# A change to a kernel

A Trainium2 kernel in Tile for eight cores. Each change is traced through the code before it is run; then its result is given, and at the end why.

## The inputs

From the reference program:

~~~python
D_MODEL = 2048
BATCH = 1
SEQ = 512
DEPTH = 1
HEAD_DIM = 128
N_Q_HEADS = 8
N_KV_HEADS = 2
Q_GROUP = N_Q_HEADS // N_KV_HEADS
ATTN_W = N_Q_HEADS * HEAD_DIM
KV_W = N_KV_HEADS * HEAD_DIM
Q_BLOCK = 128
ROPE_AXIS_DIM = HEAD_DIM // 2
ROPE_THETA = 10000.0
GRID_W = 64
CONV_W = D_MODEL // 2
CONV_K = 3
OFF_Q = 0
OFF_K = OFF_Q + ATTN_W
OFF_V = OFF_K + KV_W
OFF_CH = OFF_V + KV_W
OFF_CB = OFF_CH + CONV_W
OFF_CC = OFF_CB + CONV_W
OFF_GA = OFF_CC + CONV_W
OFF_GC = OFF_GA + D_MODEL
W_IN = OFF_GC + D_MODEL
PEER_HEADS = 8
PEER_N_KEYS = 128
PEER_N_EXPERTS = PEER_N_KEYS * PEER_N_KEYS
PEER_DK = 256
PEER_HALF = PEER_DK // 2
PEER_TOPK = 16
PEER_CHUNK = 128
PLE_DIM = 256
EPS = 1e-6
kernel_name = 'hybrid_gqa_shortconv_peer_encoder_block'
_drawn_inputs = setup_float32
def setup_float32(seed: int = 0) -> dict:
    key = jax.random.key(0)
    ks = jax.random.split(key, 20)
    f32 = jnp.float32
    nrm = lambda k, shape, s: jax.random.normal(k, shape, f32) * s
    gain = lambda k, shape: 1.0 + 0.05 * jax.random.normal(k, shape, f32)
    return {
        'x': nrm(ks[0], (BATCH, SEQ, D_MODEL), 1.0),
        'p': nrm(ks[1], (DEPTH, BATCH, SEQ, PLE_DIM), 1.0),
        'g_mix': gain(ks[2], (DEPTH, D_MODEL)),
        'w_in': nrm(ks[3], (DEPTH, D_MODEL, W_IN), D_MODEL ** -0.5),
        'g_q': gain(ks[4], (DEPTH, HEAD_DIM)),
        'g_k': gain(ks[5], (DEPTH, HEAD_DIM)),
        'conv_w': nrm(ks[6], (DEPTH, CONV_K, CONV_W), CONV_K ** -0.5),
        'w_attn_out': nrm(ks[7], (DEPTH, ATTN_W, D_MODEL), ATTN_W ** -0.5),
        'w_conv_out': nrm(ks[8], (DEPTH, CONV_W, D_MODEL), CONV_W ** -0.5),
        'w_out': nrm(ks[9], (DEPTH, D_MODEL, D_MODEL), D_MODEL ** -0.5),
        'g_ffn': gain(ks[10], (DEPTH, D_MODEL)),
        'w_peer_q': nrm(ks[11], (DEPTH, D_MODEL, PEER_HEADS * PEER_DK), D_MODEL ** -0.5),
        'peer_sub_keys': nrm(ks[12], (DEPTH, PEER_HEADS, 2, PEER_N_KEYS, PEER_HALF), PEER_HALF ** -0.5),
        'peer_u': nrm(ks[13], (DEPTH, PEER_N_EXPERTS, D_MODEL), D_MODEL ** -0.5),
        'peer_v': nrm(ks[14], (DEPTH, PEER_N_EXPERTS, D_MODEL), PEER_HEADS ** -0.5),
        'g_ple': gain(ks[15], (DEPTH, D_MODEL)),
        'w_ple': nrm(ks[16], (DEPTH, PLE_DIM, D_MODEL), PLE_DIM ** -0.5),
        'w_ple_gate': nrm(ks[17], (DEPTH, D_MODEL, D_MODEL), D_MODEL ** -0.5),
    }
def setup_float32(seed=0):
    import zlib
    import numpy as np
    out = dict(_drawn_inputs(seed))
    spreads = {}
    factors = {'g_q': 8.0, 'g_k': 7.56, 'g_ple': 6.606}
    for name, (base, spread) in spreads.items():
        noise = np.random.default_rng([zlib.crc32(name.encode()), seed]).standard_normal(out[name].shape)
        drawn = base * np.exp(spread * noise) if base else spread * noise
        out[name] = __import__('jax').numpy.asarray(drawn.astype(out[name].dtype))
    for name, factor in factors.items():
        out[name] = (out[name] * factor).astype(out[name].dtype)
    return out
def setup_inputs():
    return {k: jnp.asarray(v).astype(jnp.bfloat16) for k, v in setup_float32(0).items()}
~~~

## The kernel

This version passes the check below. Parts that the changes do not touch are left out, as marked.

~~~python
import contextlib
import numpy as np
import concourse.bass as bass
from concourse import mybir
from concourse.libnrt import PhysicalAddress
from concourse.replica_groups import get_dma_mask_from_physical, logical_to_physical_core_id
BF = mybir.dt.bfloat16
FP16 = mybir.dt.float16
F32 = mybir.dt.float32
U32 = mybir.dt.uint32
ALU = mybir.AluOpType
ACTF = mybir.ActivationFunctionType
AX = ("core_a", "core_b", "hbm")
GROUPS = [list(range(8))]
K = 1024
EPS = 1e-6
NWARM = 12
SEQ, D = 512, 2048
OFF_K, OFF_V, OFF_CH, OFF_CB, OFF_CC, OFF_GA, OFF_GC = 1024, 1280, 1536, 2560, 3584, 4608, 6656
def input_shard_spec():
    return {
        "p": (None, None, AX, None),
        "conv_w": (None, None, AX),
        "w_attn_out": (None, None, AX),
        "w_conv_out": (None, None, AX),
        "w_out": (None, AX, None),
        "w_peer_q": (None, None, AX),
        "peer_sub_keys": (None, AX, None, None, None),
        "peer_u": (None, AX, None),
        "peer_v": (None, AX, None),
    }
def _tables():
    inv = 10000.0 ** (-np.arange(0, 64, 2, dtype=np.float32) / 64.0)
    p = np.arange(128)
    row = np.stack([2 * i + p // 64 for i in range(4)], 1).astype(np.float32)
    ang = np.concatenate(
        [(row[:, :, None] * inv[None, None, :]).reshape(128, 128), (p % 64).astype(np.float32)[:, None] * inv[None, :]], 1
    )
    return np.concatenate([np.cos(ang), np.sin(ang)], axis=1).astype(np.float32)
def kernel(tc, ins, outs):
    nc = tc.nc
    out = outs[0]
    eye = np.concatenate([np.eye(128), np.tile(np.arange(128), (128, 1))], axis=1).astype(np.float16)
    eye_d = nc.inline_tensor(eye, name="eye")
    tab_d = nc.inline_tensor(_tables(), name="tables")
    tk = _tables().reshape(128, 2, 160)
    tabk_d = nc.inline_tensor(
        np.ascontiguousarray(
            np.stack(
                [np.concatenate([tk[:, :, 32 * i : 32 * i + 32], tk[:, :, 128:160]], 2).reshape(128, 128) for i in range(4)]
            )
        ),
        name="tablesk",
    )
    pid = nc.sync.partition_id()
    ktile = nc.sync.snap(pid % 4)
    ppid = nc.tensor.partition_id()
    ptok = nc.tensor.snap((ppid % 4) * 128)
    pslot = [nc.tensor.snap((ppid // 4) * 4 + i) for i in range(4)]
    kvo = nc.sync.snap((pid // 4) * 128)
    own = nc.sync.snap(pid * 128)
    own2 = nc.sync.snap(pid * 256)
    tok = nc.sync.snap(pid * 64)
    st = contextlib.ExitStack()
    with st:
        st.enter_context(tc.manual_schedule(engines={mybir.EngineType.PE, mybir.EngineType.SP}))
        mem = st.enter_context(tc.tile_pool(name="mem", bufs=1))
        psp = st.enter_context(tc.tile_pool(name="psp", bufs=8, space=bass.MemoryType.PSUM))
        def T(name, shape, dt, off):
            return mem.tile(shape, dt, name=name, offset=int(off))
        nps = [0]
        def P(dt=F32):
            nps[0] += 1
            n = 512 if dt == F32 else 1024
            return psp.tile([128, n], dt, name=f"ps{nps[0]}", tag="bank")
        B0 = 192 * K
        c16 = T("c16", [128, 256], FP16, 98 * K)
        tabs = T("tabs", [128, 320], F32, 96 * K)
        identb = T("identb", [128, 128], BF, B0)
        halfb = T("halfb", [128, 128], BF, B0 + 512)
        iota = T("iota", [128, 128], FP16, B0 + 768)
        onesb = T("onesb", [128, 128], BF, B0 + 1024)
        identf2 = T("identf2", [128, 128], F32, B0 + 1536)
        gv = T("gv", [128, 64], F32, B0 + 2048)
        keysT = T("keysT", [128, 2, 128], F32, B0 + 2304)
        xoT = T("xoT", [128, 16, 64], BF, B0 + 3328)
        x1 = T("x1", [128, 16, 64], F32, B0 + 5376)
        small = B0 + 9472
        epst = T("epst", [128, 1], F32, small + 800)
        nc.gpsimd.memset(epst[:], EPS)
        mhalf = T("mhalf", [128, 1], F32, small + 768)
        nc.gpsimd.memset(mhalf[:], -0.5)
        def rsqrt(dst, src, shape):
            nc.gpsimd.tensor_tensor(out=dst, in0=src, in1=mhalf[:].to_broadcast(shape), op=ALU.pow)
        gr = T("gr", [64, 128], BF, small)
        nc.vector.memset(gr[:], 0.0)
        warm = T("warm", [128, 1], F32, small + 928)
        nc.scalar.activation(out=warm[:], in_=epst[:], func=ACTF.Sqrt)
        xts = []
        w_in = ins["w_in"][0].rearrange("(k p) n -> p k n", p=128)
        wga = T("wga", [128, 16, 256], BF, 24 * K)
        def load_wga(ks):
            nc.sync.dma_start(out=wga[:, ks, :], in_=w_in[:, ks, bass.ds(own2 + OFF_GA, 256)])
        for i in range(4):
            if i == 3:
                load_wga(slice(0, 8))
            t = T(f"x{i}", [128, D], BF, 40 * K + 4 * K * i)
            nc.sync.dma_start(out=t[:], in_=ins["x"][0, 128 * i : 128 * (i + 1), :])
            xts.append(t)
            if i == 0:
                nc.sync.dma_start(out=c16[:], in_=eye_d[:, :])
            if i == 1:
                for k, nm in enumerate(("g_mix", "g_ffn", "g_ple")):
                    nc.sync.dma_start(out=gr[16 * k : 16 * k + 16, :], in_=ins[nm][0].rearrange("(a b) -> a b", b=128))
                nc.sync.dma_start(out=gr[50:53, :], in_=ins["conv_w"][0])
        def load_w(name, off, cols, base):
            t = T(name, [128, 16, cols], BF, base)
            nc.sync.dma_start(out=t[:], in_=w_in[:, :, bass.ds(off, cols)])
            return t
        load_wga(slice(8, 16))
        gqb = T("gqb", [128, 2, 128], BF, 101 * K)
        nc.sync.dma_start(out=gqb[:, 0, :], in_=ins["g_q"][0:1, :].to_broadcast([128, 128]))
        nc.sync.dma_start(out=gqb[:, 1, :], in_=ins["g_k"][0:1, :].to_broadcast([128, 128]))
        wkv = T("wkv", [128, 16, 256], BF, 0)
        for c, off in enumerate((kvo + OFF_K, kvo + OFF_V)):
            nc.sync.dma_start(out=wkv[:, :, 128 * c : 128 * (c + 1)], in_=w_in[:, :, bass.ds(off, 128)])
            if c == 0:
                tabk = T("tabk", [128, 128], F32, 109 * K)
                nc.sync.dma_start(out=tabk[:], in_=tabk_d[bass.ds(ktile, 1)].rearrange("a p f -> p (a f)"))
                nc.sync.dma_start(out=tabs[:], in_=tab_d[:, :])
        wq = load_w("wq", own, 128, 8 * K)
        wch = load_w("wch", own + OFF_CH, 128, 12 * K)
        wcc = load_w("wcc", own + OFF_CC, 128, 16 * K)
        wcb = load_w("wcb", own + OFF_CB, 128, 20 * K)
        nc.vector.memset(onesb[:], 1.0)
        identh = c16[:, 0:128]
        nc.gpsimd.tensor_copy(identb[:], identh)
        nc.gpsimd.tensor_copy(iota[:], c16[:, 128:256])
        wz = T("wz", [128, 512], BF, 144 * K)
        nc.gpsimd.memset(wz[:], 0.0)
        wps = P()
        for _ in range(NWARM):
            nc.tensor.matmul(wps[:], lhsT=wz[:, 0:128], rhs=wz[:], start=True, stop=True)
        gps = P(BF)
        nc.tensor.transpose(gps[:, 0:64], gr[:], identb[0:64, 0:64])
        identh2 = T("identh", [128, 128], FP16, B0 + 256)
        nc.gpsimd.tensor_copy(identh2[:], identh)
        nc.gpsimd.tensor_copy(identf2[:], identh)
        nc.gpsimd.tensor_scalar(out=halfb[:], in0=identh, scalar1=0.5, scalar2=None, op0=ALU.mult)
        gqk = T("gqk", [128, 2, 128], F32, 99 * K)
        gqs = T("gqs", [128, 2, 128], F32, 100 * K)
        nc.gpsimd.tensor_copy(gqk[:], gqb[:])
        gh = gqk[:].rearrange("p n (a h j) -> p (n a) h j", a=2, h=2)
        gsh = gqs[:].rearrange("p n (a h j) -> p (n a) h j", a=2, h=2)
        nc.gpsimd.tensor_scalar(out=gsh[:, :, 0, :], in0=gh[:, :, 1, :], scalar1=-1.0, scalar2=None, op0=ALU.mult)
        nc.gpsimd.tensor_copy(gsh[:, :, 1, :], gh[:, :, 0, :])
        ra = T("ra", [128, 4, 128], F32, 104 * K)
        rb = T("rb", [128, 4, 128], F32, 106 * K)
        rka = T("rka", [128, 1, 128], F32, 108 * K)
        rkb = T("rkb", [128, 1, 128], F32, 108 * K + 512)
        for dst, tb, g4, n, lo, nt in (
            (rka, tabk, gqk, 1, 0, 1), (rkb, tabk, gqs, 1, 64, 1), (ra, tabs, gqk, 0, 0, 4), (rb, tabs, gqs, 0, 160, 4),
        ):
            d5 = dst[:].rearrange("p i (a h j) -> p i a h j", a=2, h=2)
            g5 = g4[:, n, :].rearrange("p (a h j) -> p a h j", a=2, h=2)
            crow = tb[:, lo : lo + 32 * nt].rearrange("p (i j) -> p i j", j=32)
            ccol = tb[:, lo + 32 * nt : lo + 32 * nt + 32]
            for h in range(2):
                nc.gpsimd.tensor_tensor(
                    out=d5[:, :, 0, h, :], in0=crow, in1=g5[:, 0, h, :].unsqueeze(1).to_broadcast([128, nt, 32]),
                    op=ALU.mult,
                )
                nc.gpsimd.tensor_tensor(
                    out=d5[:, :, 1, h, :], in0=ccol.unsqueeze(1).to_broadcast([128, nt, 32]),
                    in1=g5[:, 1, h, :].unsqueeze(1).to_broadcast([128, nt, 32]), op=ALU.mult,
                )
        ssq = T("ssq", [128, 4, 2], F32, small + 256)
        rst = T("rst", [128, 4], F32, small + 288)
        hps = [P(FP16) for _ in range(8)]
        xns = [T(f"xn{i}", [128, D], FP16, 128 * K + 4 * K * i) for i in range(4)]
        def square(i):
            ca = 1152 if i == 3 else 1472
            nc.scalar.activation(out=xns[i][:, 0:ca], in_=xts[i][:, 0:ca], func=ACTF.Square, accum_out=ssq[:, i, 0:1])
            nc.vector.scalar_tensor_tensor(
                out=xns[i][:, ca:D], in0=xts[i][:, ca:D], scalar=1.0, in1=xts[i][:, ca:D], op0=ALU.mult, op1=ALU.mult,
                accum_out=ssq[:, i, 1:2],
            )
        def norm_stat(i):
            nc.vector.tensor_tensor(out=ssq[:, i, 0:1], in0=ssq[:, i, 0:1], in1=ssq[:, i, 1:2], op=ALU.add)
            nc.scalar.activation(
                out=ssq[:, i, 0:1], in_=ssq[:, i, 0:1], func=ACTF.Sqrt, scale=1.0 / D, bias=epst[:]
            )
        def norm_mult(i):
            nc.vector.reciprocal(rst[:, i : i + 1], ssq[:, i, 0:1])
            for cs in (slice(0, 1024), slice(1024, D)) if i == 3 else (slice(0, D),):
                nc.vector.tensor_scalar(
                    out=xns[i][:, cs], in0=xts[i][:, cs], scalar1=rst[:, i : i + 1], scalar2=None, op0=ALU.mult
                )
        def x_transposes(i):
            for dt in range(16):
                o = 256 * (dt % 4) + 128 * (i % 2)
                nc.tensor.transpose(
                    hps[4 * (i // 2) + dt // 4][:, o : o + 128], xns[i][:, 128 * dt : 128 * (dt + 1)], c16[:, 0:128]
                )
        hT = T("hT", [128, 16, 512], FP16, 144 * K)
        def h_evac(hf, on_act, dts=range(16)):
            for dt in dts:
                o = 256 * (dt % 4)
                src = hps[4 * hf + dt // 4][:, o : o + 256]
                dst = hT[:, dt, 256 * hf : 256 * hf + 256]
                if dt in on_act:
                    nc.scalar.activation(out=dst, in_=src, func=ACTF.Copy, scale=gv[:, dt : dt + 1])
                else:
                    nc.vector.tensor_scalar(out=dst, in0=src, scalar1=gv[:, dt : dt + 1], scalar2=None, op0=ALU.mult)
        def zhalf(ps, w, c0, hf):
            for dt in (0, 4, 1, 5, 2, 6, 3, 7, 8, 12, 9, 13, 10, 14, 11, 15):
                nc.tensor.matmul(
                    ps[:, 256 * hf : 256 * hf + 256], lhsT=w[:, dt, c0 : c0 + 128],
                    rhs=hT[:, dt, 256 * hf : 256 * hf + 256], start=(hf == 0 and dt == 0), stop=(dt == 15),
                    skip_group_check=True,
                )
        early = tc.manual_schedule(engines={mybir.EngineType.DVE, mybir.EngineType.Activation})
        early.__enter__()
        square(0)
        norm_stat(0)
        square(1)
        norm_mult(0)
        x_transposes(0)
        norm_stat(1)
        nc.vector.tensor_copy(gv[:], gps[:, 0:64])
        norm_mult(1)
        square(2)
        x_transposes(1)
        nc.vector.tensor_tensor(out=ssq[:, 2, 0:1], in0=ssq[:, 2, 0:1], in1=ssq[:, 2, 1:2], op=ALU.add)
        h_evac(0, (0,), (0, 4, 5))
        nc.scalar.activation(
            out=ssq[:, 2, 0:1], in_=ssq[:, 2, 0:1], func=ACTF.Sqrt, scale=1.0 / D, bias=epst[:]
        )
        h_evac(0, (1, 2, 3, 8, 9, 10, 11), (1, 2, 3, 6, 7, 8, 9, 10, 11, 12, 13, 14, 15))
        norm_mult(2)
        gap = [P(), P()]
        zhalf(gap[0], wga, 0, 0)
        square(3)
        norm_stat(3)
        norm_mult(3)
        zhalf(gap[1], wga, 128, 0)
        x_transposes(2)
        x_transposes(3)
        h_evac(1, (0, 1, 2, 3, 8, 9, 10, 11), (0, 4, 1, 5, 2, 6, 3, 7, 8, 12, 9, 13, 10, 14, 11, 15))
        zhalf(gap[0], wga, 0, 1)
        zhalf(gap[1], wga, 128, 1)
        early.__exit__(None, None, None)
        identh = identh2
        def zcol(w, c0=0):
            ps = P()
            for dt in range(16):
                nc.tensor.matmul(
                    ps[:], lhsT=w[:, dt, c0 : c0 + 128], rhs=hT[:, dt, :], start=(dt == 0), stop=(dt == 15)
                )
            return ps
        def gate_tanh(nm, pss, off):
            res = []
            for ct, ps in enumerate(pss):
                sg = T(f"sg{nm}{ct}", [128, 512], F32, off + 2 * K * ct)
                nc.scalar.activation(out=sg[:], in_=ps[:], func=ACTF.Tanh, scale=0.5)
                res.append(sg)
            return res
        def evac(i, dst, src):
            if i % 2 == 0:
                nc.scalar.copy(dst, src)
            else:
                nc.vector.tensor_copy(dst, src)
        u_in = ins["peer_u"][0].rearrange("(i j) d -> i j d", j=128)
        UN = [40]
        un, uT = [], []
        def load_un(e):
            t = T(f"un{e}", [128, D], BF, UN[e] * K)
            nc.sync.dma_start(out=t[:], in_=u_in[e])
            un.append(t)
        def transpose_un():
            e = len(uT)
            ut = T(f"uT{e}", [128, 16, 128], BF, 64 * K + 4 * K * e)
            for hh in range(2):
                ps = P(BF)
                for j in range(8):
                    dt = 8 * hh + j
                    nc.tensor.transpose(ps[:, 128 * j : 128 * (j + 1)], un[e][:, 128 * dt : 128 * (dt + 1)], identb[:])
                evac(0 if e else hh, ut[:, 8 * hh : 8 * hh + 8, :].rearrange("p a b -> p (a b)"), ps[:])
            uT.append(ut)
        qq = T("qq", [128, 4, 128], FP16, 116 * K)
        qkT = T("qkT", [128, 2, 512], FP16, 114 * K)
        qst = T("qst", [128, 5, 2], F32, small + 832)
        kvs = T("kvs", [128, 256], BF, 101 * K + 512)
        kva = T("kva", [128, 8, 256], BF, 160 * K)
        def norm_rope(ps, n, s0, sq, qn, t1, t2, a_tab, b_tab, dst):
            for k in range(n):
                nc.scalar.activation(
                    out=sq[:, k, :], in_=ps[:, 128 * k : 128 * k + 128], func=ACTF.Square,
                    accum_out=qst[:, s0 + k, 0:1],
                )
            nc.scalar.activation(
                out=qst[:, s0 : s0 + n, 0], in_=qst[:, s0 : s0 + n, 0], func=ACTF.Sqrt, scale=1.0 / 128.0, bias=epst[:]
            )
            nc.vector.reciprocal(qst[:, s0 : s0 + n, 1], qst[:, s0 : s0 + n, 0])
            for k in range(n):
                nc.vector.tensor_scalar(
                    out=qn[:, k, :], in0=ps[:, 128 * k : 128 * k + 128], scalar1=qst[:, s0 + k, 1:2], scalar2=None,
                    op0=ALU.mult,
                )
            nc.gpsimd.tensor_tensor(out=t1[:], in0=qn[:], in1=a_tab, op=ALU.mult)
            qnh = qn[:].rearrange("p n (a h j) -> p (n a) h j", a=2, h=2)
            t2h = t2[:].rearrange("p n (a h j) -> p (n a) h j", a=2, h=2)
            rbh = b_tab.rearrange("p n (a h j) -> p (n a) h j", a=2, h=2)
            for h in range(2):
                nc.vector.tensor_tensor(
                    out=t2h[:, :, h, :], in0=qnh[:, :, 1 - h, :], in1=rbh[:, :, h, :], op=ALU.mult
                )
            nc.vector.tensor_tensor(out=dst, in0=t1[:], in1=t2[:], op=ALU.add)
        kvp = P()
        for dt in range(16):
            nc.tensor.matmul(
                kvp[:, 0:256], lhsT=hT[:, dt, bass.ds(ptok, 128)], rhs=wkv[:, dt, :], start=(dt == 0), stop=(dt == 15)
            )
        nc.scalar.copy(kvs[:, 128:256], kvp[:, 128:256])
        norm_rope(
            kvp, 1, 4, T("ksq", [128, 1, 128], F32, 119 * K), T("kn", [128, 1, 128], F32, 119 * K + 512),
            T("kt1", [128, 1, 128], F32, 117 * K), T("kt2", [128, 1, 128], F32, 117 * K + 512), rka[:], rkb[:],
            kvs[:, 0:128].bitcast(FP16).unsqueeze(1),
        )
        with tc.collective(replica_groups=GROUPS, shared_outs=[kva[:]], sems=1) as cc:
# ... lines 331 to 347 left out
        for hh in range(2):
            ps = P()
            for k in range(2):
                i = 2 * hh + k
                for dt in range(16):
                    nc.tensor.matmul(
                        ps[:, 128 * k : 128 * k + 128], lhsT=hT[:, dt, 128 * i : 128 * (i + 1)], rhs=wq[:, dt, :],
                        start=(k == 0 and dt == 0), stop=(dt == 15), skip_group_check=True,
                    )
            norm_rope(
# ... lines 358 to 360 left out
            )
        sga = gate_tanh("a", gap, 120 * K)
        load_un(0)
        scale = float(128.0**-0.5)
        chs = T("chs", [128, 512], F32, 50 * K)
        cu = T("cu", [128, 520], F32, 172 * K)
# ... lines 367 to 372 left out
        def softmax(i):
            sp = P()
            nc.tensor.matmul(sp[:], lhsT=qkT[:, 0, 128 * i : 128 * (i + 1)], rhs=qkT[:, 1, :], start=True, stop=True)
            mx = T(f"mx{i}", [128, 4], F32, small + 320 + 32 * i)
            nc.vector.tensor_reduce(out=mx[:, 0:1], in_=sp[:], axis=mybir.AxisListType.X, op=ALU.max)
            nc.vector.tensor_scalar(out=mx[:, 1:2], in0=mx[:, 0:1], scalar1=-scale, scalar2=None, op0=ALU.mult)
            pe = T(f"pe{i}", [128, 512], FP16, 108 * K + K * i)
            nc.scalar.activation(
                out=pe[:], in_=sp[:], func=ACTF.Exp, bias=mx[:, 1:2], scale=scale, accum_out=mx[:, 2:3]
            )
            nc.vector.reciprocal(mx[:, 3:4], mx[:, 2:3])
            nc.vector.tensor_scalar(out=pe[:], in0=pe[:], scalar1=mx[:, 3:4], scalar2=None, op0=ALU.mult)
            pes.append(pe)
        def p_transpose(i):
            tp = P(FP16)
            for s in range(4):
                nc.tensor.transpose(tp[:, 128 * s : 128 * (s + 1)], pes[i][:, 128 * s : 128 * (s + 1)], identh[:])
            pT = T(f"pT{i}", [128, 4, 128], FP16, 104 * K + K * i)
            nc.vector.tensor_copy(pT[:].rearrange("p a b -> p (a b)"), tp[:, 0:512])
            return pT
        def o_part(i, pT):
            ops = P()
            for s in range(4):
                nc.tensor.matmul(ops[:, 0:128], lhsT=kva[:, bass.ds(pslot[s], 1), 128:256].rearrange("p a f -> p (a f)"), rhs=pT[:, s, :], start=(s == 0), stop=(s == 3))
            nc.scalar.copy(oT[:, 128 * i : 128 * (i + 1)], ops[:, 0:128])
        nc.scalar.copy(chs[:], zcol(wch)[:])
        for n in range(2):
            tp = P(FP16)
            for i in range(4):
                src = (
                    qq[:, i, :]
                    if n == 0
                    else kva[:, bass.ds(pslot[i], 1), 0:128].rearrange("p a f -> p (a f)").bitcast(FP16)
                )
                nc.tensor.transpose(tp[:, 128 * i : 128 * (i + 1)], src, identh[:])
            nc.vector.tensor_copy(qkT[:, n, :], tp[:, 0:512])
        ccp = P()
        for dt in range(16):
            if dt == 4:
                softmax(0)
            if dt == 8:
                softmax(1)
            nc.tensor.matmul(ccp[:], lhsT=wcc[:, dt, :], rhs=hT[:, dt, :], start=(dt == 0), stop=(dt == 15))
        softmax(2)
        softmax(3)
        nc.vector.tensor_tensor(out=cu[:, 1:513], in0=ccp[:], in1=chs[:], op=ALU.mult)
        nc.gpsimd.tensor_scalar(out=acc[:], in0=cu[:, 0:512], scalar1=gv[:, 50:51], scalar2=None, op0=ALU.mult)
        cbp = P()
        pts = []
        for dt in range(16):
            if dt in (2, 6, 10, 14):
                pts.append(p_transpose(dt // 4))
            nc.tensor.matmul(cbp[:], lhsT=wcb[:, dt, :], rhs=hT[:, dt, :], start=(dt == 0), stop=(dt == 15))
        for sc_ in (1, 2):
            nc.vector.scalar_tensor_tensor(
                out=acc[:], in0=cu[:, sc_ : sc_ + 512], scalar=gv[:, 50 + sc_ : 51 + sc_], in1=acc[:],
                op0=ALU.mult, op1=ALU.add,
            )
        for i in range(4):
            o_part(i, pts[i])
        nc.vector.tensor_tensor(out=cvT[:], in0=cbp[:], in1=acc[:], op=ALU.mult)
        cva = T("cva", [128, 8, 512], BF, 136 * K)
        oa = T("oa", [128, 8, 512], BF, 128 * K)
# ... lines 436 to 440 left out
        sgc = gate_tanh("c", [zcol(wgc, 0), zcol(wgc, 128)], 124 * K)
        nc.scalar.activation(out=warm[:], in_=sgc[1][:, 0:1], func=ACTF.Sqrt, scale=0.0, bias=epst[:])
        wpl = T("wpl", [128, 2, D], BF, 0)
        nc.gpsimd.tensor_copy(wpl[0:1, 0, 0:1], oT[0:1, 0:1])
# ... lines 445 to 447 left out
        NPE = 1
# ... lines 449 to 459 left out
        for ct in range(2):
# ... lines 461 to 466 left out
            nc.vector.scalar_tensor_tensor(
                out=t2[:], in0=sgc[ct][:], scalar=1.0, in1=yc[:], op0=ALU.add, op1=ALU.mult
            )
            mt2.append(t2)
# ... lines 471 to 475 left out
        for ct in range(2):
# ... lines 477 to 482 left out
            for h in range(2):
                t1 = T(f"mt1{ct}{h}", [128, 8, 32], F32, 108 * K + 2 * K * ct + K * h)
                m = T(f"m{ct}{h}", [128, 8, 32], BF, 116 * K + K * ct + 512 * h)
                def half(a):
                    return a.rearrange("p (s t) -> p s t", t=64)[:, :, 32 * h : 32 * h + 32]
                nc.vector.scalar_tensor_tensor(
                    out=t1[:], in0=half(sga[ct][:]), scalar=1.0, in1=half(ya[:]), op0=ALU.add, op1=ALU.mult
                )
                nc.vector.tensor_tensor(out=m[:], in0=t1[:], in1=half(mt2[ct][:]), op=ALU.add)
                mh.append(m)
            ms.append(mh)
        HG = [(h, g) for h in range(2) for g in range(2)]
# ... lines 495 to 499 left out
        def ple_product(pT2, h):
            ps = P()
            for k in range(2):
                for q in range(4):
                    nc.tensor.matmul(
                        ps[32 * q : 32 * q + 32, :], lhsT=pT2[:, k, 32 * h : 32 * h + 32],
                        rhs=wpl[:, k, 512 * q : 512 * q + 512], start=(k == 0), stop=(k == 1), skip_group_check=True,
                    )
            nc.scalar.activation(out=ple[:, h, :], in_=ps[:], func=ACTF.Copy, scale=0.5)
        def x1_sum(h, g):
            ps = P()
            gs, hs = slice(8 * g, 8 * g + 8), slice(32 * h, 32 * h + 32)
            for r in range(8):
                nc.tensor.matmul(ps[:, 0:256], lhsT=halfb[:], rhs=r2[h, g][:, r, :], start=(r == 0), stop=False)
            nc.tensor.matmul(ps[:, 0:256], lhsT=identb[:], rhs=xoT[:, gs, hs], start=False, stop=True)
            psv = ps[:, 0:256].rearrange("p (a t) -> p a t", t=32)
            nc.scalar.activation(out=sq1[:, gs, hs], in_=psv, func=ACTF.Square)
            nc.vector.tensor_tensor(
                out=x1g[:, gs, hs], in0=psv, in1=gv[:, 16 + 8 * g : 24 + 8 * g].unsqueeze(2).to_broadcast([128, 8, 32]),
                op=ALU.mult,
            )
            nc.vector.tensor_copy(x1[:, gs, hs], psv)
        ssp = [None, None]
        h2o = []
        def x1_squares(h, g):
            first = ssp[h] is None
            if first:
                ssp[h] = P()
            for dt in range(8 * g, 8 * g + 8):
                nc.tensor.matmul(
                    ssp[h][:, 0:32], lhsT=onesb[:], rhs=sq1[:, dt, 32 * h : 32 * h + 32],
                    start=(first and dt == 8 * g), stop=(not first and dt == 8 * g + 7),
                )
        def h2_own(h):
            rs1 = T(f"rs1_{h}", [128, 32], F32, small + 512 + 128 * h)
            nc.scalar.activation(out=rs1[:], in_=ssp[h][:, 0:32], func=ACTF.Sqrt, scale=1.0 / D, bias=epst[:])
            nc.vector.reciprocal(rs1[:], rs1[:])
            t = T(f"h2o_{h}", [128, 16, 32], FP16, 54 * K + K * h)
            for g in range(2):
                gs = slice(8 * g, 8 * g + 8)
                nc.vector.tensor_tensor(
                    out=t[:, gs, :], in0=x1g[:, gs, 32 * h : 32 * h + 32],
                    in1=rs1[:].unsqueeze(1).to_broadcast([128, 8, 32]), op=ALU.mult,
                )
            h2o.append(t)
        def x1_sum_dve(h, g):
            gs, hs = slice(8 * g, 8 * g + 8), slice(32 * h, 32 * h + 32)
            f4 = T(f"e4_{h}{g}", [128, 4, 256], F32, 104 * K)
            f2 = T(f"e2_{h}{g}", [128, 2, 256], F32, 108 * K)
            f1 = T(f"e1_{h}{g}", [128, 256], F32, 110 * K)
            r = r2[h, g]
            nc.vector.tensor_tensor(out=f4[:], in0=r[:, 0:4, :], in1=r[:, 4:8, :], op=ALU.add)
            nc.vector.tensor_tensor(out=f2[:], in0=f4[:, 0:2, :], in1=f4[:, 2:4, :], op=ALU.add)
            nc.vector.tensor_tensor(out=f1[:], in0=f2[:, 0, :], in1=f2[:, 1, :], op=ALU.add)
            nc.vector.scalar_tensor_tensor(
                out=x1[:, gs, hs], in0=f1[:].rearrange("p (a t) -> p a t", t=32), scalar=0.5, in1=xoT[:, gs, hs],
                op0=ALU.mult, op1=ALU.add,
            )
            nc.vector.tensor_tensor(
                out=x1g[:, gs, hs], in0=x1[:, gs, hs],
                in1=gv[:, 16 + 8 * g : 24 + 8 * g].unsqueeze(2).to_broadcast([128, 8, 32]), op=ALU.mult,
            )
        def w_out_part(h, g, js):
            for j in js:
                dt = 8 * g + j
                ps = P()
                for ct in range(2):
                    nc.tensor.matmul(
                        ps[:, 0:256], lhsT=wo[:, ct, 128 * dt : 128 * (dt + 1)],
                        rhs=ms[ct][h][:].rearrange("p s t -> p (s t)"), start=(ct == 0), stop=(ct == 1),
                    )
                evac(1 if j % 4 == 3 and (h, g) != (1, 1) else 0, s2[h, g][:, :, j, :], ps[:, 0:256].rearrange("p (s t) -> p s t", t=32))
        pool_order = tc.manual_schedule(engines={mybir.EngineType.Pool, mybir.EngineType.DVE, mybir.EngineType.Activation})
        pool_order.__enter__()
        with tc.collective(replica_groups=GROUPS, shared_outs=[r2[k][:] for k in HG], sems=4) as cc:
            def w_out_send(h, g):
                sem = cc.sems[2 * h + g]
                inc = cc.remote_dma_broadcast_einops(
                    r2[h, g][:], s2[h, g][:].rearrange("p s a t -> p s (a t)"), remote_sem=sem,
                    rearrange="R p S f -> S p R f",
                )
                cc.wait_inc(sem, inc, acquire=[r2[h, g][:]])
# ... lines 582 to 588 left out
        x1_sum(0, 1)
        nc.scalar.activation(out=sq1[:, 0:8, 0:32], in_=x1[:, 0:8, 0:32], func=ACTF.Square)
        ple_product(pT2, 1)
        x1_squares(0, 1)
# ... lines 593 to 599 left out
        h2_own(1)
        h2 = {(h, g): T(f"h2_{h}{g}", [128, 8, 256], FP16, 144 * K + 4 * K * (2 * h + g)) for h, g in HG}
        with tc.collective(replica_groups=GROUPS, shared_outs=[h2[k][:] for k in HG], sems=4, stream="h2") as cc:
            for h, g in HG:
# ... lines 604 to 607 left out
                cc.wait_inc(cc.sems[2 * h + g], inc, acquire=[h2[h, g][:]])
        pool_order.__exit__(None, None, None)
        while len(uT) < NPE:
            transpose_un()
        def h2k(dt, h):
            return h2[h, dt // 8][:, :, 32 * (dt % 8) : 32 * (dt % 8) + 32]
# ... lines 614 to 619 left out
        for h, g in HG:
            for a in range(2):
                for dt in range(8 * g, 8 * g + 8):
                    nc.tensor.matmul(
                        pqp[a][:, 256 * h : 256 * h + 256], lhsT=wpq[:, dt, 128 * a : 128 * (a + 1)], rhs=h2k(dt, h),
                        start=(h == 0 and dt == 0), stop=(dt == 15), skip_group_check=True,
                    )
        for a in range(2):
            evac(a, pqs[:, a, :], pqp[a][:])
        hid = []
        def u_tile():
            e = len(hid)
            hd = T(f"hid{e}", [128, 512], BF, 176 * K + K * e)
            ps = P()
            for h in range(2):
                for dt in range(16):
                    nc.tensor.matmul(
                        ps[:, 256 * h : 256 * h + 256], lhsT=uT[e][:, dt, :], rhs=h2k(dt, h),
                        start=(h == 0 and dt == 0), stop=(dt == 15), skip_group_check=True,
                    )
            nc.scalar.activation(out=hd[:], in_=ps[:], func=ACTF.Gelu)
            hid.append(hd)
        u_tile()
        sc = T("sc", [128, 4, 2, 128], F32, 160 * K)
        sc2 = T("sc2", [128, 4, 2, 128], F32, 164 * K)
        for i in range(4):
            ps = P()
            for a in range(2):
                nc.tensor.matmul(
                    ps[:, 128 * a : 128 * (a + 1)], lhsT=pqs[:, a, 128 * i : 128 * (i + 1)], rhs=keysT[:, a, :],
                    start=(a == 0), stop=True, skip_group_check=True,
                )
            nc.scalar.copy(sc[:, i, :, :].rearrange("p a b -> p (a b)"), ps[:, 0:256])
        for e in range(1, 4):
            u_tile()
        iota8 = T("iota8", [128, 128, 8], FP16, 76 * K)
        nc.gpsimd.tensor_copy(iota8[:], iota[:].unsqueeze(2).to_broadcast([128, 128, 8]))
        for e in range(4, 7):
            u_tile()
        NEG = -3.0e38
# ... lines 660 to 674 left out
        for i in range(4):
            nc.vector.tensor_tensor(
                out=cand[:, i, :].rearrange("p (a b) -> p a b", b=16),
                in0=sv[:, i, 0, :].unsqueeze(2).to_broadcast([128, 16, 16]),
                in1=sv[:, i, 1, :].unsqueeze(1).to_broadcast([128, 16, 16]), op=ALU.add,
            )
            nc.vector.max(tv[:, i, 0:8], cand[:, i, :])
# ... lines 682 to 684 left out
            nc.vector.max_index(tp[:, i, 8:16], tv[:, i, 8:16], cand2[:, i, :])
        pk = T("pk", [128, 4, 3, 16], FP16, 170 * K)
        tau = T("tau", [128, 2, 4, 16], U32, 170 * K + 512)
        taf = T("taf", [128, 2, 4, 16], F32, 171 * K)
        nc.vector.tensor_scalar(out=tau[:, 0], in0=tp[:], scalar1=4, scalar2=None, op0=ALU.logical_shift_right)
        nc.vector.tensor_scalar(out=tau[:, 1], in0=tp[:], scalar1=15, scalar2=None, op0=ALU.bitwise_and)
        nc.vector.tensor_copy(taf[:].rearrange("p a b c -> p (a b c)"), tau[:].rearrange("p a b c -> p (a b c)"))
        eq = T("eq", [128, 4, 16, 16], F32, 136 * K)
        for a in range(2):
# ... lines 694 to 698 left out
            nc.vector.tensor_tensor(
                out=eq[:], in0=eq[:], in1=sif[:, :, a, :].unsqueeze(2).to_broadcast([128, 4, 16, 16]), op=ALU.mult
            )
            with nc.allow_low_precision("integers below 128 are exact in fp16"):
                nc.vector.tensor_reduce(out=pk[:, :, a, :], in_=eq[:], axis=mybir.AxisListType.X, op=ALU.add)
        ex = T("ex", [128, 4, 16], F32, 171 * K + 512)
        es = T("es", [128, 8], F32, 171 * K + 768)
        nc.vector.tensor_tensor(
            out=ex[:], in0=tv[:], in1=tv[:, :, 0:1].to_broadcast([128, 4, 16]), op=ALU.subtract
        )
        nc.scalar.activation(out=ex[:], in_=ex[:], func=ACTF.Exp)
        nc.vector.tensor_reduce(out=es[:, 0:4], in_=ex[:], axis=mybir.AxisListType.X, op=ALU.add)
        nc.vector.reciprocal(es[:, 4:8], es[:, 0:4])
        nc.vector.tensor_tensor(
            out=pk[:, :, 2, :], in0=ex[:], in1=es[:, 4:8].unsqueeze(2).to_broadcast([128, 4, 16]), op=ALU.mult
        )
        kp = P(FP16)
        for i in range(4):
            nc.tensor.transpose(
                kp[0:48, 128 * i : 128 * (i + 1)], pk[:, i].rearrange("p a b -> p (a b)"), identh[:]
            )
        pkT = T("pkT", [48, 512], FP16, small + 1024)
        nc.vector.tensor_copy(
            pkT[:].rearrange("p (s h t) -> p h s t", s=8, h=2), kp[0:48, 0:512].rearrange("p (h s t) -> p h s t", s=8, h=2)
        )
        dpool = st.enter_context(tc.tile_pool(name="dpk", bufs=1, space=bass.MemoryType.DRAM))
        pkd = dpool.tile([3, 8, 16, 64], FP16, name="pkd")
        it = T("it", [128, 3, 64], FP16, small + 2048)
        mark = T("mark", [1, 16], FP16, small + 960)
        nc.vector.tensor_copy(mark[:], pk[0:1, 0, 0, :])
        with tc.collective(replica_groups=GROUPS, shared_outs=[pkd[:], mark[:]], sems=1) as cc:
# ... lines 730 to 736 left out
        for b in range(4):
# ... lines 738 to 741 left out
            vt.append(t)
        gsn = T("gsn", [128, 128, 64], FP16, 128 * K)
        def g_chunk(c):
            b = c % 3
            ts = slice(8 * c, 8 * c + 8)
            p1 = T(f"p1_{c}", [128, 128, 8], FP16, 64 * K + 4 * K * b)
            p2 = T(f"p2_{c}", [128, 128, 8], FP16, 66 * K + 4 * K * b)
# ... lines 749 to 794 left out
        VG = [[(0, 4), (4, 4), (8, 4), (12, 4)], [(0, 4), (4, 4), (8, 4), (12, 2), (14, 2)]]
# ... lines 796 to 886 left out
        def x2_transposes(h, xp, ks):
            for k in ks:
                nc.tensor.transpose(
                    xp[:, 128 * k : 128 * k + 128], x2[h][:, k].rearrange("p q t -> p (q t)"), identf2[:]
                )
            nc.scalar.copy(xnf[h][:, 128 * ks[0] : 128 * ks[-1] + 128], xp[:, 128 * ks[0] : 128 * ks[-1] + 128])
# ... lines 893 to 918 left out
        def store_half(h):
            w = 512 // NC7[h]
            with tc.If(pid == 0):
                for c in range(NC7[h]):
                    for q in range(4):
                        nc.sync.dma_start(
                            out=ov[h, q][:, :, w * c : w * c + w], in_=fa[h][c][32 * q : 32 * q + 32, :, :]
                        )
        def e6(h, gs):
            return tc.collective(replica_groups=GROUPS, shared_outs=[r6[h][g][:] for g in gs], sems=len(gs))
# ... lines 929 to 966 left out
~~~

## The check

Each version is built for the chip and then run in the instruction-level simulator with its race detector on. The run must end, and the outputs must be finite and agree with the reference within bounds. A version can fail by a data race, a semaphore race, a deadlock, NaN or inf, wrong values, a read of memory that it has not written, or a refusal by the build. The simulator fills memory that was never written with NaN and refuses most reads of bytes that still belong to an earlier tile. Tile gives a tile its slot at its first write; tiles of one tag take their slots in the order in which the code first writes them, while other ready work may be reordered; a deadlock over slots is found when the kernel is built. The race detector takes semaphore waits and drains, with what follows from them, as order. Queue order serves between TensorE's matmuls and transposes, except in the row-tile case below; on another engine it does not order a compute instruction's write after an earlier compute instruction's read, whatever the distance. It also counts as data races, when nothing orders them, two engines on one PSUM bank and 32-partition quadrant, reads included; two matmuls from different row tiles of one tiling mode into one bank and quadrant; and two Pool instructions in which different Q7 cores both read or both write the same 16 partitions, the cores being counted from each operand's start partition. A wait on an engine's compute instruction covers its earlier compute instructions. Most reads of SBUF or PSUM bytes last written under another tensor's name are refused, padding included.

## Change 1, to the kernel above

~~~diff
--- before.py
+++ after.py
@@ -14,7 +14,9 @@
 GROUPS = [list(range(8))]
 K = 1024
 EPS = 1e-6
-NWARM = 12
+NWARM = 8
+RS_UP = 32.0
+ACT_PAIRS = (0, 2, 4, 7)
 SEQ, D = 512, 2048
 OFF_K, OFF_V, OFF_CH, OFF_CB, OFF_CC, OFF_GA, OFF_GC = 1024, 1280, 1536, 2560, 3584, 4608, 6656
 def input_shard_spec():
@@ -102,8 +104,10 @@
         def load_wga(ks):
             nc.sync.dma_start(out=wga[:, ks, :], in_=w_in[:, ks, bass.ds(own2 + OFF_GA, 256)])
         for i in range(4):
+            if i == 2:
+                load_wga(slice(0, 8))
             if i == 3:
-                load_wga(slice(0, 8))
+                load_wga(slice(8, 12))
             t = T(f"x{i}", [128, D], BF, 40 * K + 4 * K * i)
             nc.sync.dma_start(out=t[:], in_=ins["x"][0, 128 * i : 128 * (i + 1), :])
             xts.append(t)
@@ -113,11 +117,11 @@
                 for k, nm in enumerate(("g_mix", "g_ffn", "g_ple")):
                     nc.sync.dma_start(out=gr[16 * k : 16 * k + 16, :], in_=ins[nm][0].rearrange("(a b) -> a b", b=128))
                 nc.sync.dma_start(out=gr[50:53, :], in_=ins["conv_w"][0])
+        load_wga(slice(12, 16))
         def load_w(name, off, cols, base):
             t = T(name, [128, 16, cols], BF, base)
             nc.sync.dma_start(out=t[:], in_=w_in[:, :, bass.ds(off, cols)])
             return t
-        load_wga(slice(8, 16))
         gqb = T("gqb", [128, 2, 128], BF, 101 * K)
         nc.sync.dma_start(out=gqb[:, 0, :], in_=ins["g_q"][0:1, :].to_broadcast([128, 128]))
         nc.sync.dma_start(out=gqb[:, 1, :], in_=ins["g_k"][0:1, :].to_broadcast([128, 128]))
@@ -176,79 +180,88 @@
                 )
         ssq = T("ssq", [128, 4, 2], F32, small + 256)
         rst = T("rst", [128, 4], F32, small + 288)
-        hps = [P(FP16) for _ in range(8)]
+        hb = [P() for _ in range(6)]
+        gap = [P(), P()]
         xns = [T(f"xn{i}", [128, D], FP16, 128 * K + 4 * K * i) for i in range(4)]
+        dg = [T(f"dg{i}", [128, 128], FP16, 145 * K + 256 * i - 1024) for i in range(4)]
         def square(i):
-            ca = 1152 if i == 3 else 1472
+            ca = (1120, 1120, 1024, 1024)[i]
             nc.scalar.activation(out=xns[i][:, 0:ca], in_=xts[i][:, 0:ca], func=ACTF.Square, accum_out=ssq[:, i, 0:1])
             nc.vector.scalar_tensor_tensor(
                 out=xns[i][:, ca:D], in0=xts[i][:, ca:D], scalar=1.0, in1=xts[i][:, ca:D], op0=ALU.mult, op1=ALU.mult,
                 accum_out=ssq[:, i, 1:2],
             )
-        def norm_stat(i):
-            nc.vector.tensor_tensor(out=ssq[:, i, 0:1], in0=ssq[:, i, 0:1], in1=ssq[:, i, 1:2], op=ALU.add)
+            nc.vector.tensor_scalar(
+                out=ssq[:, i, 1:2], in0=ssq[:, i, 1:2], scalar1=1.0 / D, scalar2=EPS, op0=ALU.mult, op1=ALU.add
+            )
             nc.scalar.activation(
-                out=ssq[:, i, 0:1], in_=ssq[:, i, 0:1], func=ACTF.Sqrt, scale=1.0 / D, bias=epst[:]
-            )
-        def norm_mult(i):
-            nc.vector.reciprocal(rst[:, i : i + 1], ssq[:, i, 0:1])
-            for cs in (slice(0, 1024), slice(1024, D)) if i == 3 else (slice(0, D),):
-                nc.vector.tensor_scalar(
-                    out=xns[i][:, cs], in0=xts[i][:, cs], scalar1=rst[:, i : i + 1], scalar2=None, op0=ALU.mult
-                )
-        def x_transposes(i):
-            for dt in range(16):
-                o = 256 * (dt % 4) + 128 * (i % 2)
-                nc.tensor.transpose(
-                    hps[4 * (i // 2) + dt // 4][:, o : o + 128], xns[i][:, 128 * dt : 128 * (dt + 1)], c16[:, 0:128]
-                )
+                out=rst[:, i : i + 1], in_=ssq[:, i, 0:1], func=ACTF.Sqrt, scale=1.0 / D, bias=ssq[:, i, 1:2]
+            )
+        def diag(i):
+            nc.vector.tensor_scalar(
+                out=dg[i][:], in0=c16[:, 0:128], scalar1=RS_UP, scalar2=rst[:, i : i + 1], op0=ALU.mult, op1=ALU.divide
+            )
+        def x_transposes(i, pairs):
+            for p in pairs:
+                for k in range(2):
+                    dt = 2 * p + k
+                    nc.tensor.matmul(
+                        hb[p % 6][:, 256 * k + 128 * (i % 2) : 256 * k + 128 * (i % 2) + 128],
+                        lhsT=xts[i][:, 128 * dt : 128 * (dt + 1)], rhs=dg[i][:],
+                        start=(i % 2 == 0 and k == 0), stop=True, skip_group_check=True,
+                    )
         hT = T("hT", [128, 16, 512], FP16, 144 * K)
-        def h_evac(hf, on_act, dts=range(16)):
+        def h_evac(hf, pairs):
+            for p in pairs:
+                for k in range(2):
+                    dt = 2 * p + k
+                    src = hb[p % 6][:, 256 * k : 256 * k + 256]
+                    dst = hT[:, dt, 256 * hf : 256 * hf + 256]
+                    if p in ACT_PAIRS:
+                        nc.scalar.activation(out=dst, in_=src, func=ACTF.Copy, scale=gv[:, dt : dt + 1])
+                    else:
+                        nc.vector.tensor_scalar(out=dst, in0=src, scalar1=gv[:, dt : dt + 1], scalar2=None, op0=ALU.mult)
+        zn = [0]
+        def zhalf(hf, dts):
             for dt in dts:
-                o = 256 * (dt % 4)
-                src = hps[4 * hf + dt // 4][:, o : o + 256]
-                dst = hT[:, dt, 256 * hf : 256 * hf + 256]
-                if dt in on_act:
-                    nc.scalar.activation(out=dst, in_=src, func=ACTF.Copy, scale=gv[:, dt : dt + 1])
-                else:
-                    nc.vector.tensor_scalar(out=dst, in0=src, scalar1=gv[:, dt : dt + 1], scalar2=None, op0=ALU.mult)
-        def zhalf(ps, w, c0, hf):
-            for dt in (0, 4, 1, 5, 2, 6, 3, 7, 8, 12, 9, 13, 10, 14, 11, 15):
-                nc.tensor.matmul(
-                    ps[:, 256 * hf : 256 * hf + 256], lhsT=w[:, dt, c0 : c0 + 128],
-                    rhs=hT[:, dt, 256 * hf : 256 * hf + 256], start=(hf == 0 and dt == 0), stop=(dt == 15),
-                    skip_group_check=True,
-                )
+                for c in range(2):
+                    nc.tensor.matmul(
+                        gap[c][:, 256 * hf : 256 * hf + 256], lhsT=wga[:, dt, 128 * c : 128 * c + 128],
+                        rhs=hT[:, dt, 256 * hf : 256 * hf + 256], start=(zn[0] == 0), stop=(zn[0] % 16 == 15),
+                        skip_group_check=True,
+                    )
+                zn[0] += 1
         early = tc.manual_schedule(engines={mybir.EngineType.DVE, mybir.EngineType.Activation})
         early.__enter__()
+        A, B = range(6), range(6, 8)
         square(0)
-        norm_stat(0)
+        diag(0)
+        x_transposes(0, A)
         square(1)
-        norm_mult(0)
-        x_transposes(0)
-        norm_stat(1)
-        nc.vector.tensor_copy(gv[:], gps[:, 0:64])
-        norm_mult(1)
+        nc.vector.tensor_copy(gv[:, 16:64], gps[:, 16:64])
+        nc.vector.tensor_scalar(out=gv[:, 0:16], in0=gps[:, 0:16], scalar1=1.0 / RS_UP, scalar2=None, op0=ALU.mult)
+        diag(1)
+        x_transposes(1, A)
+        h_evac(0, (0, 1))
+        x_transposes(0, B)
+        x_transposes(1, B)
+        h_evac(0, (2, 3, 4, 5))
         square(2)
-        x_transposes(1)
-        nc.vector.tensor_tensor(out=ssq[:, 2, 0:1], in0=ssq[:, 2, 0:1], in1=ssq[:, 2, 1:2], op=ALU.add)
-        h_evac(0, (0,), (0, 4, 5))
-        nc.scalar.activation(
-            out=ssq[:, 2, 0:1], in_=ssq[:, 2, 0:1], func=ACTF.Sqrt, scale=1.0 / D, bias=epst[:]
-        )
-        h_evac(0, (1, 2, 3, 8, 9, 10, 11), (1, 2, 3, 6, 7, 8, 9, 10, 11, 12, 13, 14, 15))
-        norm_mult(2)
-        gap = [P(), P()]
-        zhalf(gap[0], wga, 0, 0)
+        h_evac(0, B)
+        diag(2)
+        zhalf(0, (2, 0, 3, 1, 6, 4, 7, 5))
+        zhalf(0, (10, 8, 11, 9))
+        x_transposes(2, (2, 3, 4, 5))
+        zhalf(0, (12, 14, 13, 15))
+        x_transposes(2, (0, 1))
         square(3)
-        norm_stat(3)
-        norm_mult(3)
-        zhalf(gap[1], wga, 128, 0)
-        x_transposes(2)
-        x_transposes(3)
-        h_evac(1, (0, 1, 2, 3, 8, 9, 10, 11), (0, 4, 1, 5, 2, 6, 3, 7, 8, 12, 9, 13, 10, 14, 11, 15))
-        zhalf(gap[0], wga, 0, 1)
-        zhalf(gap[1], wga, 128, 1)
+        diag(3)
+        x_transposes(3, A)
+        h_evac(1, (0, 1))
+        x_transposes(2, B)
+        x_transposes(3, B)
+        h_evac(1, (2, 3, 4, 5, 6, 7))
+        zhalf(1, (2, 0, 3, 1, 6, 4, 7, 5, 10, 8, 11, 9, 12, 14, 13, 15))
         early.__exit__(None, None, None)
         identh = identh2
         def zcol(w, c0=0):
~~~

### Trace

1. The diff, hunk by hunk.
- Constants: `NWARM` goes from 12 to 8; `RS_UP = 32.0` and `ACT_PAIRS` are new.
- `wga` loads: the slices become 0:8, 8:12 and 12:16 of the 16 k-rows, on the SP queue.
- PSUM: eight FP16 `hps` tiles become six F32 `hb` tiles, and `gap` is created beside them (tag "bank", 8 slots).
- SBUF: `dg0..dg3`, each [128,128] FP16, at `145 * K + 256 * i - 1024`.
- `square` takes in the statistics; `norm_stat` and `norm_mult` go. `diag` builds a scaled diagonal.
- `x_transposes` becomes a matmul of raw `xts` by `dg`, in pairs, into `hb[p % 6]`.
- `h_evac` works by pairs from F32 PSUM; `zhalf` interleaves both `gap` banks.
- The early schedule is rewritten, and `gv[:, 0:16]` is divided by 32.

2. `wga` loads. Slices 0:8, 8:12 and 12:16 cover rows 0..15 once each. `load_wga` is defined before the loop, and `load_w` does not depend on the moved call. The tile is complete before `zhalf` reads it.

3. Warm-up. `wz` is 512 × 2 = 1024 bytes at 144K, written by Pool and read by eight matmuls into `wps`. The smaller count changes no data: nothing reads `wps`.

4. PSUM slots. First writes come in the order `wps`, `gps`, `hb[0..5]`, which is eight banks. `gap[0]` and `gap[1]` are first written by `zhalf(0, ...)`. They need the banks of `wps` (last access: the warm-up) and `gps` (last reads: the two `gv` writes, placed after `square(1)`). Those reads precede `zhalf` and wait on nothing later, so the PSUM slots close.

5. Accumulation flags. For pair p, `start` holds at even i and k = 0. That clears the bits over the whole bank; k = 1 lands on clear columns and overwrites. The odd token tile writes columns 128..255 and 384..511, also clear. Pairs 6 and 7 reuse `hb[0]` and `hb[1]`, again with a start at even i. By the PSUM rule in the Trainium skill, a matmul without `first_mm` overwrites where the bit is clear, so every value is right. For `gap`, `zn[0] == 0` gives a start to both c, then columns 256..511 are first written at zn = 16 with clear bits. Stops fall at zn = 15 and 31. These flags hold.

6. Arithmetic. Vector makes ssq1/D + EPS. The Scalar Sqrt takes ssq0/D plus that as a [128,1] bias, giving the RMS. `diag` computes eye × 32 / RMS, so column t of x transposed is scaled by 32/RMS. `gv[:, 0:16]` carries 1/32, and `h_evac` multiplies it in. Zeros divided by a positive RMS stay zero. The product x·32/RMS is small in F32 PSUM. Columns 16..63 of `gv` are copied unscaled. The mix of BF `lhsT` and FP16 `rhs` also occurs in the printed `zhalf` operands. Values are correct if `dg` is intact.

7. Where does `dg` live? With K = 1024, the offsets are 144K + 256·i: `dg0` at 144K, `dg1` at 144K+256, `dg2` at 144K+512, `dg3` at 144K+768, ending at 145K. `wz` fills exactly that range, but its last reader is the warm-up, so `dg0` can follow it. `xn3` spans 140K to 144K and does not touch it.

8. What else covers 144K..145K? `hT = T("hT", [128, 16, 512], FP16, 144 * K)` spans 144K..160K. Row dt = 0 is 512 × 2 = 1024 bytes, exactly 144K..145K. `hT[:, 0, 0:256]` covers `dg0` and `dg1`; `hT[:, 0, 256:512]` covers `dg2` and `dg3`. Are the lifetimes apart? The schedule decides.

9. First half by hand. `diag(0)` and `diag(1)` write `dg0` and `dg1`; `x_transposes(0, A)` and `(1, A)` read them for pairs 0..5. Then `h_evac(0, (0, 1))` has p = 0, k = 0, dt = 0: Scalar (0 is in `ACT_PAIRS`) writes `hT[:, 0, 0:256]`, the first write of `hT`. Only after that come `x_transposes(0, B)` and `x_transposes(1, B)`, whose operand is `rhs=dg[i][:]`. So `dg0` and `dg1` still have readers after `hT` has claimed their bytes.

10. Could the B transposes run before that write? Pair 6 goes to `hb[6 % 6]` = `hb[0]`, which the evacuation of pair 0 must read first; pair 7 goes to `hb[1]`, which pair 1 must vacate. PE is under manual schedule, and the data needs the same order. Thus B waits for the evacuation of pair 0. That evacuation writes `hT`, whose space is free only once `dg0` and `dg1` have seen all their accessors, B among them. This is a closed cycle: `hT` first write → release of `dg0` → B matmul on `hb[0]` → evacuation of pair 0, which is itself the `hT` first write.

11. Second half, briefly. `dg2` is first written by `diag(2)`, after `hT` holds 144K..160K. It would need `hT` released, yet `hT` is read by `zhalf(1, ...)`, `zcol` and `kvp`, all later and dependent on `x_transposes(2, ...)` through `dg2`. A second cycle of the same kind follows, and `dg3` repeats it.

12. Does the outcome differ if the overlap were handled only as address dependencies? Then `x_transposes(0, B)` would read bytes last written as `hT`, which the check refuses as foreign bytes. Step 9's order makes that certain as well. The release of a tile depends on all its accessors, and a tile takes its space at its first write. The `wpl[0:1, 0, 0:1]` copy ahead of its later use fits that way of claiming space. The cycle over slots is therefore met first, when the kernel is built.

13. Remaining engine order. Vector and Scalar run `square(2)` before `h_evac(0, B)`; neither waits on PE there beyond B. `x_transposes(2, (0, 1))` follows the evacuation of pairs 6 and 7 from `hb[0]` and `hb[1]`. In the second half, `x_transposes(2, B)` follows `h_evac(1, (0, 1))`. Apart from `dg`, no cycle or unordered PSUM access appears.

14. Weighing. Flags, scales, loads and PSUM banks close. The `dg` tiles share row 0 of `hT` while both are live, on every schedule. The forecast is a deadlock over SBUF space at build time; a refused read of another tile's bytes is the second possibility.

Verdict before the run: it deadlocks (chance of passing: 4 in 100).

### Result

The version deadlocked.

~~~text
concourse.bass_interp.DeadlockException: Deadlock detected!
Tile hT_222 (needed by I-261, InstActivation from kernel.py::221) is waiting for a slot of tag 'offset=147456 bytes=16384 bufs=1 align_bytes=32' of pool 'mem' (bufs=1); live tiles on the bytes of that tag's free slots: dg0_218, dg1_219.
If tiles on the same bytes must be live at the same time, give one of them other bytes, for example with offset= or a larger ring window.
Core 0, ins I-262, InstActivation from kernel.py::221 deadlocked waiting for instruction I-261, InstActivation from kernel.py::221 to start in instruction I-262
Core 0, ins I-264, InstTensorScalarPtr from kernel.py::223 deadlocked waiting for instruction I-263, InstTensorScalarPtr from kernel.py::223 to start in instruction I-264
Core 0, ins I-265, InstMatmult from kernel.py::208 deadlocked waiting for instruction I-261, InstActivation from kernel.py::221 to complete in instruction I-265
Core 0, ins I-265, InstMatmult from kernel.py::208 deadlocked waiting for instruction I-262, InstActivation from kernel.py::221 to complete in instruction I-265
Core 0, ins I-266, InstMatmult from kernel.py::208 deadlocked waiting for instruction I-265, InstMatmult from kernel.py::208 to start in instruction I-266
Core 0, ins I-267, InstMatmult from kernel.py::208 deadlocked waiting for instruction I-263, InstTensorScalarPtr from kernel.py::223 to complete in instruction I-267
Core 0, ins I-267, InstMatmult from kernel.py::208 deadlocked waiting for instruction I-264, InstTensorScalarPtr from kernel.py::223 to complete in instruction I-267
Core 0, ins I-267, InstMatmult from kernel.py::208 deadlocked waiting for instruction I
~~~

## Trying a fix

Step 10 found this fault: the waiting `hT_222` is its `hT`, offset=147456 is 144 * 1024, live `dg0_218` and `dg1_219` are the holders, and I-261 is the pair-0 evacuation that I-265 awaits. The message is cut. All four `dg` tiles need bytes outside `hT`.

~~~diff
--- before.py
+++ after.py
@@ -184,5 +184,5 @@
         gap = [P(), P()]
         xns = [T(f"xn{i}", [128, D], FP16, 128 * K + 4 * K * i) for i in range(4)]
-        dg = [T(f"dg{i}", [128, 128], FP16, 145 * K + 256 * i - 1024) for i in range(4)]
+        dg = [T(f"dg{i}", [128, 128], FP16, 127 * K + 256 * i) for i in range(4)]
         def square(i):
             ca = (1120, 1120, 1024, 1024)[i]
~~~

The four tiles fill 127K to 128K, ending where `xn0` begins. No tile written before `early.__exit__` covers those bytes; the printed later owner is `sgc1`, whose write can wait for the last B matmul. Both `hT` cycles of steps 10 and 11 open. The PSUM order and flags of steps 4 and 5 hold. The remaining risk is a second fault in the rewritten schedule, or the numerical bounds. Chance of passing: 88 in 100.

The patched version stopped with an error in the simulator.

~~~text
concourse.bass_interp.WorkerFailure: Worker process crashed during simulation: 1 (exit code 1), 2 (exit code 1), 3 (exit code 1), 4 (exit code 1), 5 (exit code 1), 7 (exit code 1), 8 (exit code 1)
Worker 1 raised NotImplementedError: DVE TensorScalarPtr wait:S[Activation_88]>=3 out=[dt.float16@dg0_218_set:[[128, 128], [1, 128]]] in=[dt.float16@c16_106_set:[[256, 128], [1, 128]], 32, dt.float32@rst_205_set:[[4, 128], [1, 1]]] op0=AluOpType.mult reverse0=False op1=AluOpType.divide reverse1=False apply_transpose=False is_tensor_scalar_addr=False is_scalar_tensor_tensor=False is_tensor_tensor_scan=False negate_second_output=False  update:S[DVE_88]++1 layer=timed_kernel: divide has no VectorE implementation on trn2 (neuron-cc rejects it); use GpSimd
(The other workers' errors are in this exception's `raised`, and on stderr.)
~~~

### A second try, on top of the first

The first fault is gone: `dg0_218` now reaches its own write, and the run shows a second fault that the deadlock hid. Worker 1 raised the printed error on a DVE TensorScalarPtr whose output is `dg0_218` and whose inputs are `c16_106`, 32 and `rst_205`, with op0 mult and op1 divide. That is `diag(0)`: the change's `op1=ALU.divide` asks Vector for a division, which the message says has no VectorE implementation on trn2. Every later `diag(i)` repeats it; no other printed line divides. The repair has to supply 32/RMS without that operation. The kernel before the change used `nc.vector.reciprocal` on the RMS and then multiplied. Doing the same inside `diag` keeps the work on Vector, in its manual order; the Pool engine named by the message would leave that order.

~~~diff
--- before.py
+++ after.py
@@ -199,6 +199,7 @@
             )
         def diag(i):
+            nc.vector.reciprocal(rst[:, i : i + 1], rst[:, i : i + 1])
             nc.vector.tensor_scalar(
-                out=dg[i][:], in0=c16[:, 0:128], scalar1=RS_UP, scalar2=rst[:, i : i + 1], op0=ALU.mult, op1=ALU.divide
+                out=dg[i][:], in0=c16[:, 0:128], scalar1=RS_UP, scalar2=rst[:, i : i + 1], op0=ALU.mult, op1=ALU.mult
             )
         def x_transposes(i, pairs):
~~~

Column i of `rst` is written by the Scalar Sqrt, inverted in place by Vector and read only by the multiply, so Tile orders all three. The diagonal holds 32/RMS, near 32 in FP16, and the zeros stay zero. In-place reciprocal also serves `rs1`. No bytes or PSUM tiles are added. What remains is that the matmuls and evacuations after `diag(0)` may not have run yet, so a third fault could still show. Chance of passing: 88 in 100.

The patched version passed the check.

The run confirms that moving `dg` and replacing the division are together enough for the check; the patched version was not run on a chip. The patch cures both faults and keeps the change's schedule. It gives up the single instruction that scaled and divided: each `diag(i)` now has one more Vector instruction. The choice of 127K over other free bytes is not proven to matter. No other printed place needs the same repair.

## Why change 1 failed

A tile placed by offset takes its bytes at its first write, and a tile already there gives them up only after all its accessors. The rule comes from Tile's slot handling and the deadlock message. Before the change nothing but `wz` shared the bytes of `hT` this early. Its readers, the warm-up matmuls, come before the first write of `hT` and wait for nothing that follows it.

The second fault has its own rule, which comes from the simulator's message: on trn2 a division is no operation of a Vector `tensor_scalar`. `nc.vector.reciprocal` followed by a multiply gives the same scaling, and `norm_mult` did it that way before the change.

On a chip. The build stops while the instructions are being ordered, so no program exists and nothing reaches a chip.

The trace in hindsight. The forecast of a deadlock was right. Steps 8 to 10 decided it. Step 12's other case, a refused read under address dependencies alone, was not run. Step 11's second cycle, for `dg2` and `dg3`, follows from the same overlap, but no run showed it by itself; the patched version lacks it. Step 4's finding that the PSUM slots of `gap` close is borne out, since the patched version passed with `gap` created where the change put it. Step 6 worked out the values of `diag` but did not ask whether Vector can divide, and so missed the second fault, which the deadlock hid.

To carry over. When a new tile is placed by offset on bytes of another tile, list the last uses of the tile written first against the first write of the other, especially where recycled PSUM banks make those uses wait for that very write. Ask also of each new operation whether its engine has it.
